# A change to a kernel

A Trainium2 kernel in raw Bass. Each change is traced through the code before it is run; then its result is given, and at the end why.

## The inputs

From the reference program:

~~~python
D_MODEL = 1024
BATCH = 1
SEQ = 256
DEPTH = 2
N_A_LAYERS = DEPTH // 2
N_B_LAYERS = DEPTH - N_A_LAYERS
NSA_HEADS = 16
NSA_KV_HEADS = 4
NSA_GROUP = NSA_HEADS // NSA_KV_HEADS
HEAD_DIM = 64
CMP_BLOCK = 32
CMP_STRIDE = 16
SEL_BLOCK = 64
SEL_TOP_N = 16
WINDOW = 512
PHI_HIDDEN = 256
NSA_Q_W = NSA_HEADS * HEAD_DIM
NSA_KV_W = NSA_KV_HEADS * HEAD_DIM
NSA_IN_W = NSA_Q_W + 6 * NSA_KV_W + 3 * NSA_HEADS
DIFF_HEADS = 8
DIFF_QK_DIM = 64
DIFF_V_DIM = 128
DIFF_Q_W = DIFF_HEADS * 2 * DIFF_QK_DIM
DIFF_V_W = DIFF_HEADS * DIFF_V_DIM
ROT_DIM = HEAD_DIM // 4
ROPE_THETA = 500000.0
FFN_DIM = 2752
CONV_WIDTH = 3
Q_BLOCK = 128
EPS = 1e-6
NEG = -1e30
FORCE = 1e4
kernel_name = "yoco_nsa_diffattn_convglu_trunk"
_drawn_inputs = setup_inputs
def setup_inputs(seed: int = 0) -> dict:
    key = jax.random.key(seed)
    ks = jax.random.split(key, 24)
    f32 = jnp.float32
    def nrm(k, shape, fan):
        return jax.random.normal(k, shape, f32) * (fan ** -0.5)
    def gain(k, shape):
        return 1.0 + 0.02 * jax.random.normal(k, shape, f32)
    NA, NB = N_A_LAYERS, N_B_LAYERS
    return {
        "x": jax.random.normal(ks[0], (BATCH, SEQ, D_MODEL), f32),
        "attn_norm_g": gain(ks[1], (DEPTH, D_MODEL)),
        "ffn_norm_g": gain(ks[2], (DEPTH, D_MODEL)),
        "nsa_w_in": nrm(ks[3], (NA, D_MODEL, NSA_IN_W), D_MODEL),
        "nsa_w_out": nrm(ks[4], (NA, NSA_Q_W, D_MODEL), NSA_Q_W),
        "nsa_phi_pe": 0.1 * jax.random.normal(ks[5], (NA, 2, CMP_BLOCK, HEAD_DIM), f32),
        "nsa_phi_w1": nrm(ks[6], (NA, 2, CMP_BLOCK * HEAD_DIM, PHI_HIDDEN), CMP_BLOCK * HEAD_DIM),
        "nsa_phi_b1": 0.02 * jax.random.normal(ks[7], (NA, 2, PHI_HIDDEN), f32),
        "nsa_phi_w2": nrm(ks[8], (NA, 2, PHI_HIDDEN, HEAD_DIM), PHI_HIDDEN),
        "kv_norm_g": gain(ks[9], (D_MODEL,)),
        "kv_w": nrm(ks[10], (D_MODEL, DIFF_Q_W + DIFF_V_W), D_MODEL),
        "diff_w_q": nrm(ks[11], (NB, D_MODEL, DIFF_Q_W), D_MODEL),
        "diff_lambda": 0.1 * jax.random.normal(ks[12], (NB, 4, DIFF_QK_DIM), f32),
        "diff_subln_g": gain(ks[13], (NB, DIFF_V_DIM)),
        "diff_w_out": nrm(ks[14], (NB, DIFF_V_W, D_MODEL), DIFF_V_W),
        "ffn_w_in": nrm(ks[15], (DEPTH, D_MODEL, 2 * FFN_DIM), D_MODEL),
        "ffn_conv_w": nrm(ks[16], (DEPTH, CONV_WIDTH, 2 * FFN_DIM), CONV_WIDTH),
        "ffn_conv_b": 0.02 * jax.random.normal(ks[17], (DEPTH, 2 * FFN_DIM), f32),
        "ffn_w_out": nrm(ks[18], (DEPTH, FFN_DIM, D_MODEL), FFN_DIM),
        "final_norm_g": gain(ks[19], (D_MODEL,)),
    }
def setup_inputs(seed=0):
    import zlib
    import numpy as np
    out = dict(_drawn_inputs(seed))
    spreads = {}
    factors = {'attn_norm_g': 3.997,
     'nsa_phi_b1': 5.357,
     'kv_norm_g': 4.29,
     'diff_subln_g': 22.225,
     'final_norm_g': 8.031,
     'ffn_norm_g': 2.855,
     'ffn_conv_b': 3.061}
    for name, (base, spread) in spreads.items():
        noise = np.random.default_rng([zlib.crc32(name.encode()), seed]).standard_normal(out[name].shape)
        drawn = base * np.exp(spread * noise) if base else spread * noise
        out[name] = jnp.asarray(drawn.astype(out[name].dtype))
    for name, factor in factors.items():
        out[name] = (out[name] * factor).astype(out[name].dtype)
    return out
~~~

## The kernel

This version passes the check below. Parts that the changes do not touch are left out, as marked.

~~~python
import math
from contextlib import ExitStack
import numpy as np
import concourse.bass as bass
from concourse import mybir
F32 = mybir.dt.float32
F32R = mybir.dt.float32r
BF16 = mybir.dt.bfloat16
I32 = mybir.dt.int32
ALU = mybir.AluOpType
ACT = mybir.ActivationFunctionType
AX = mybir.AxisListType
P = 128
D, S = 1024, 256
TT = S // P
KT = D // P
HEADS, KVH, GROUP, HD = 16, 4, 4, 64
CMP_BLOCK, CMP_STRIDE = 32, 16
NCMP = S // CMP_STRIDE - 1
CP = NCMP + 1
PHI = 256
DH, DV = 8, 128
ROT = HD // 4
FFN = 2752
NJ = -(-FFN // P)
LAST = FFN - (NJ - 1) * P
assert NJ % 2 == 0 and 2 * LAST == P
LAM_INIT = 0.8 - 0.6 * math.exp(-0.3)
# ... lines 29 to 34 stand in the diff
GROUPS = [("cmp", 2 * KV_W), ("q", 6 * HD), ("q", 5 * HD), ("q", 5 * HD + 3 * HEADS), ("k", 2 * KV_W), ("v", 2 * KV_W)]
Q_HEAD0 = [0, 0, 6, 11]
Q_HEADS = [0, 6, 5, 5]
NG = len(GROUPS)
W = 2048
NPRM = 8
OW = D + NPRM
C_A, N_A = 0, 2 * NG
C_WO, N_WO = C_A + N_A, 4
C_F0 = C_WO + N_WO
C_KV, N_KV = C_F0 + NJ, 8
C_DQ, N_DQ = C_KV + N_KV, 4
C_DO, N_DO = C_DQ + N_DQ, 4
C_F1 = C_DO + N_DO
N_PHI = 2
O_AG, O_FG, O_KG, O_SG = 0, 2 * KT, 4 * KT, 5 * KT
# ... lines 51 to 60 left out
def width_of(s):
    return 4 * GROUPS[s // 2][1] if s < N_A else W
def stage_of(s):
# ... lines 64 to 70 stand in the diff
hid_z hid_z2 hid_w hid_y hid_t hid_ready hidT_bank hidT_ready kcmp_bank kcmp_ready vcmp_bank vcmp_ready
cmp_scores cmp_masked cmp_max cmp_shift cmp_exp cmp_sum cmp_recip cmp_gate cmp_valid cmp_p cmpT_bank cmpT_ready
scores negmax probs recip factor scaled_p pT_bank pT_act pT_dve oT_bank oT_hi oT_lo
x_new u_bank u_part u_sum conv0 gate1 val1 gate2 val2 silu prod a_hi a_lo
dk_bank dk_act dk_dve dq_bank dq_act dq_dve
# ... lines 76 to 82 stand in the diff
            return ctx.enter_context(nc.sbuf_tensor(name, shape, dt))
        sem = {n: ctx.enter_context(nc.semaphore(n)) for n in SEMS}
        stage_full = [sem["stage0_full"], sem["stage1_full"]]
        stage_out_full = [sem["stage_out0_full"], sem["stage_out1_full"]]
        x = sb("x", [P, TT, D])
# ... lines 88 to 100 left out
        hB_hi = sb("hB_hi", [P, KT, S], F32R)
# ... lines 102 to 112 left out
        stat = sb("stat", [P, 660])
        gates = sb("gates", [P, TT, HEADS, 3])
        rope_t = sb("rope_t", [P, 2, TT, 8, ROT])
        psA = ctx.enter_context(nc.psum_tensor("psA", [P, 4, 512], F32))
        psT = ctx.enter_context(nc.psum_tensor("psT", [P, 2, 512], F32))
        psO = ctx.enter_context(nc.psum_tensor("psO", [P, 2, 512], F32))
# ... lines 119 to 130 left out
        squares = arena[:, 2048:4096].rearrange("p (t c) -> p t c", t=TT)
# ... lines 132 to 144 left out
        vcmp = tokB_flat[:, 0:HEADS * HD].rearrange("p (h d) -> p h d", h=HEADS)
        xs = tokB_flat.rearrange("p (t c) -> p t c", t=TT)
        o_tok = tokB_flat.rearrange("p (t h d) -> p t h d", t=TT, h=DH)
# ... lines 148 to 153 stand in the diff
        newton = stat[:, 610:610 + TT]
        eps = stat[:, 612:613]
        warm = stat[:, 613:614]
        nmx = stat[:, 72:136].rearrange("p (u c) -> p u c", c=4)
        den = stat[:, 136:200].rearrange("p (u c) -> p u c", c=4)
        rec = stat[:, 200:264].rearrange("p (u c) -> p u c", c=4)
        fac = stat[:, 264:328].rearrange("p (u c) -> p u c", c=4)
        cmx = stat[:, 328:360].rearrange("p (t h) -> p t h", t=TT)
        csum = stat[:, 360:392].rearrange("p (t h) -> p t h", t=TT)
        crec = stat[:, 392:424].rearrange("p (t h) -> p t h", t=TT)
        cfac = stat[:, 424:456].rearrange("p (t h) -> p t h", t=TT)
        gz = stat[:, 456:552].rearrange("p (t c) -> p t c", t=TT)
        lam2 = stat[:, 552:554]
# ... lines 167 to 180 left out
        def rsqrt(eng, m, t, out, step, before, done, fused=True):
            n = before
            eng.tensor_scalar(out.bitcast(I32), m.bitcast(I32), -0.5, float(0x5F3759DF), ALU.mult, ALU.add).then_inc(sem[step], 1)
            for it in range(3):
                eng.wait_ge(sem[step], n + 1)
                if fused:
# ... lines 187 to 190 left out
                    eng.scalar_tensor_tensor(out, t, 1.5, out, ALU.add, ALU.mult).then_inc(sem[step if it < 2 else done], 1)
# ... lines 192 to 197 left out
                eng.tensor_scalar(t, t, -0.5, 1.5, ALU.mult, ALU.add).then_inc(sem[step], 1)
                eng.wait_ge(sem[step], n + 4)
                eng.tensor_tensor(out, out, t, ALU.mult).then_inc(sem[step if it < 2 else done], 1)
# ... lines 201 to 205 left out
        def heads_rstd(eng, h0, nh, step, done, n=0, fused=True):
# ... lines 207 to 231 left out
        def _(sp):
# ... lines 233 to 246 left out
            for s in range(N_A):
                w4 = width_of(s)
                if s == 0:
                    for i in range(4):
                        sp.dma_start(stage[:, 0, i * w4 // 4:(i + 1) * w4 // 4], a_groups[0][i]).then_inc(
                            sem[("piece0_in", "piece1_in", "piece2_in", "stage0_full")[i]], 16)
                    for t in range(TT):
                        sp.dma_start(x[:, t, D // 2:D], a_x[1, t]).then_inc(sem["xr_in"], 16)
# ... lines 255 to 260 left out
                if s == 2:
                    sp.dma_start(cols[:, O_PE:NCOL], a_cols[:, O_PE:NCOL]).then_inc(sem["params_in"], 16)
                    sp.dma_start(cmask[:, :], a_mask).then_inc(sem["mask_in"], 16)
                if 3 <= s < 11:
                    i = s - 3
                    cs = slice(i % 4 * 512, (i % 4 + 1) * 512)
                    sp.dma_start((phi_k1, phi_v1)[i // 4][:, cs], a_phi[1 + 2 * (i // 4)][:, cs]).then_inc(sem[("phi_k_in", "phi_v_in")[i // 4]], 16)
# ... lines 268 to 273 left out
            def load_ffn(layer, first):
                f0 = layer * NJ
                for j in range(2):
                    load_main(first + j, a_ffn_in[layer, j], W)
                    if layer:
                        sp.wait_ge(sem["out_lo"], f0 + j - 1)
                    sp.dma_start(stage_out[:, j, :], a_ffn_out[layer, j]).then_inc(stage_out_full[j], 16)
                with sp.Fori(f0, f0 + NJ - 3, 2) as n:
                    for b in range(2):
                        sp.wait_ge(sem["in_lo"], n + (first - f0 + b + 1))
                        sp.dma_start(stage[:, b, :], ffn_in[2 + b:][n]).then_inc(stage_full[b], 16)
                        sp.wait_ge(sem["out_lo"], n + (b + 1))
                        sp.dma_start(stage_out[:, b, :], ffn_out[2 + b:][n]).then_inc(stage_out_full[b], 16)
            load_ffn(0, C_F0)
            for i in range(N_KV + N_DQ):
                load_main(C_KV + i, a_dq[i - 4] if 4 <= i < 8 else a_kv[i if i < 4 else i - N_DQ], W)
            for i in range(N_DO):
                load_main(C_DO + i, a_do[i], W)
            sp.wait_ge(sem["dk_bank"], 4)
# ... lines 293 to 302 stand in the diff
            cmask2 = cmask[:, :].unsqueeze(1).to_broadcast([P, 2, P])
            def three(out, xh, xl, wh, wl, start, stop):
                mm(out, xh, wh, start=start, stop=False)
                mm(out, xh, wl, start=False, stop=False)
                return mm(out, xl, wh, start=False, stop=stop)
# ... lines 308 to 310 left out
            def xT_part(src, t, ks):
                for k in ks:
                    last = pe_.transpose(free_banks[k // 2][:, (k % 2 * TT + t) * P:(k % 2 * TT + t + 1) * P],
# ... lines 314 to 331 stand in the diff
                        wait_chunk(s0 + half)
                    slot = (s0 + half) % 2
                    wh = win_hi[:, slot, 0:k_tiles * width].rearrange("p (k c) -> p k c", k=k_tiles)
                    wl = win_lo[:, slot, 0:k_tiles * width].rearrange("p (k c) -> p k c", k=k_tiles)
                    for k in range(k_tiles):
                        kk = half * k_tiles + k
# ... lines 338 to 340 left out
                        if h_waits is not None:
                            pe_.wait_ge(sem["xT_hi"], h_waits + kk + 1)
                            pe_.wait_ge(sem["xT_lo"], h_waits + kk + 1)
# ... lines 344 to 348 left out
                    last.then_inc(sem["in_used"], 1)
                    if half == 0 and between is not None:
                        between()
            def out_project(s0, h_hi, h_lo, h_waits, per_chunk, mid=None):
                for c in range(4):
# ... lines 354 to 357 left out
                    for t in range(TT):
                        for k in range(2):
                            kk = 2 * c + k
                            for n in range(2):
# ... lines 362 to 368 stand in the diff
                    last.then_inc(sem["in_used"], 1)
            def ffn(layer, first):
# ... lines 371 to 373 left out
                def up(j, b, h_waits=None, halves=True):
# ... lines 375 to 377 left out
                    for g in range(2):
                        for k in range(KT):
                            if h_waits is not None and g == 0:
                                pe_.wait_ge(sem["xT_hi"], h_waits + max(k + 1, 2))
                                pe_.wait_ge(sem["xT_lo"], h_waits + max(k + 1, 2))
                            cs = slice(k * 2 * P + g * P, k * 2 * P + g * P + P)
                            o = (psT, psO)[g][:, b, :]
                            if halves:
# ... lines 386 to 388 left out
                                for k2 in (k - 1, k):
                                    cs = slice(k2 * 2 * P + g * P, k2 * 2 * P + g * P + P)
# ... lines 391 to 397 left out
                    last.then_inc(sem["in_used"], 1)
                def up_last():
# ... lines 400 to 403 left out
                    for k in range(KT):
                        cs = slice(k * P, (k + 1) * P)
                        o = psT[:, 1, 0:S]
                        before = mm(o, win_hi[:, slot, cs], hA_hi[:, k, :], start=k == 0, stop=False)
                        mm(o, win_hi[:, slot, cs], hA_lo[:, k, :], start=False, stop=False)
                        last = mm(o, win_lo[:, slot, cs], hA_hi[:, k, :], start=False, stop=k == KT - 1)
                    before.then_inc(sem["u_bank"], 1)
                    last.then_inc(sem["in_used"], 1)
                def down(j, b, start, stop):
                    pe_.wait_ge(sem["a_lo"], j + (f0 + 1))
                    pe_.wait_ge(sem["out_lo"], j + (f0 + 1))
                    for t in range(TT):
# ... lines 416 to 422 stand in the diff
                up(1, 1)
                down(0, 0, True, False)
# ... lines 425 to 618 left out
            for y in range(2):
                nsa_pv(len(UNITS) // 2 - 1, y)
            out_project(C_WO, hB_hi, hB_lo, 0, 2 * TT)
# ... lines 622 to 628 stand in the diff
                    xT_part(x, t, (2 * b, 2 * b + 1))
            def dk_transposes():
                pe_.wait_ge(sem["rope_done"], 4 + 2)
                pe_.wait_ge(sem["xT_hi"], 4 * KT)
                pe_.wait_ge(sem["xT_lo"], 4 * KT)
# ... lines 634 to 713 left out
            def heads_T(b):
# ... lines 715 to 719 left out
                for kk in range(2):
                    for t in range(TT):
                        last = pe_.transpose(free_banks[b][:, (kk * TT + t) * P:(kk * TT + t + 1) * P], o_tok[:, t, 2 * b + kk, :], ident[:, :])
# ... lines 723 to 728 left out
            out_project(C_DO, hB_hi, hB_lo, 2 * KVH * TT, 1, next_heads)
            xsT(2)
            ffn(1, C_F1)
# ... lines 732 to 738 stand in the diff
            pool.memset(eps, EPS).then_inc(sem["eps_ready"], 1)
            norm(0)
            norm(2)
# ... lines 742 to 746 left out
        def _(act):
            def split_piece(s, i):
                cs = slice(i * width_of(0) // 4, (i + 1) * width_of(0) // 4)
# ... lines 750 to 753 left out
                act.activation(win_hi[:, s, cs], stage[:, s, cs], ACT.Copy).then_inc(sem["in_hi" if i % 2 else "first_hi"], 1)
            def split(s, halves=(0, 1)):
                n, w = stage_of(s), width_of(s)
                act.wait_ge(sem["in_used"], s - 1)
                for h in halves:
                    act.wait_ge(stage_full[n % 2], 16 * (n // 2 + 1))
                    cs = slice(h * w // 2, (h + 1) * w // 2)
                    act.activation(win_hi[:, s % 2, cs], stage[:, n % 2, cs], ACT.Copy).then_inc(sem["in_hi"], 1)
            def h_hi(dst, off, inst, lo_done=0, ks=range(KT)):
                for k in ks:
                    if k % 2 == 0:
                        act.wait_ge(sem["xT_bank"], 4 * inst + k // 2 + 1)
                        if lo_done:
# ... lines 767 to 794 stand in the diff
                def split_in(j, b, h):
                    slot = (first + b) % 2
                    if h == 0:
                        act.wait_ge(stage_full[slot], 8 * j + (16 * (stage_of(first + b) // 2 + 1) - 8 * b))
                        act.wait_ge(sem["in_used"], j + (first - 1))
                    act.activation(win_hi[:, slot, h * W // 2:(h + 1) * W // 2], stage[:, slot, h * W // 2:(h + 1) * W // 2],
                                   ACT.Copy).then_inc(sem["in_hi"], 1)
                def split_out(j, b, wait=True):
                    act.wait_ge(stage_out_full[b], 8 * j + (8 * f0 + 16 - 8 * b))
                    if wait:
                        act.wait_ge(sem["out_used"], j + (f0 - 1))
                    act.activation(wout_hi[:, b, :], stage_out[:, b, 0:D], ACT.Copy).then_inc(sem["out_hi"], 1)
                def step(j, b, split_next=True, split_wout=True, halves=True):
# ... lines 808 to 810 left out
                    for g in range(2):
                        if g == 1:
                            act.wait_ge(sem["in_used"], j + (first + 1))
                        src = (psT, psO)[g][:, b, 0:S]
                        if halves:
                            act.activation(u_part[:, g, :], (psT, psO)[g][:, b, S:2 * S], ACT.Copy).then_inc(sem["u_part"], 1)
# ... lines 817 to 821 left out
                        act.activation(conv[:, b, g, :], src, ACT.Identity,
                                       bias=prm[:, b, 4 * g + 3:4 * g + 4], scale=prm[:, b, 4 * g + 2:4 * g + 3]).then_inc(sem["conv0"], 1)
# ... lines 824 to 828 left out
                    if not (isinstance(j, int) and j + f0 < 2):
                        act.wait_ge(sem["out_used"], j + (f0 - 1))
                    act.activation(act_hi[:, b, :], prod[:, b, :], ACT.Copy).then_inc(sem["a_hi"], 1)
                    if split_wout:
                        split_out(j + 1, 1 - b, not (isinstance(j, int) and j + 1 + f0 < 2))
                def last_step():
                    act.wait_ge(sem["in_used"], first + NJ)
                    act.wait_ge(sem["conv_params"], f0 + NJ)
                    act.wait_ge(sem["prod"], f0 + NJ - 1)
                    act.activation(conv[:, 1, 0, :], psT[:, 1, 0:S], ACT.Identity, bias=prm[:, 1, 3:4], scale=prm[:, 1, 2:3]).then_inc(sem["conv0"], 2)
# ... lines 839 to 841 left out
                    act.wait_ge(sem["out_used"], f0 + NJ - 2)
                    for h, done in enumerate(("last_hi", "out_hi")):
                        cs = slice(h * D // 2, (h + 1) * D // 2)
# ... lines 845 to 885 left out
                        act.wait_ge(sem["rstd"], 1)
                    act.wait_ge(sem["in_used"], c + 1)
# ... lines 888 to 922 left out
            act.wait_ge(sem["in_used"], N_A)
            act.activation(vals_nsa[:, 1, :, :, :].rearrange("p y g d -> p (y g d)"), psA[:, 3, :], ACT.Copy, scale=rstd[:, 1:2]).then_inc(sem["proj_act"], 1)
            def exps(u, t, pre, waits_free, banks=None):
# ... lines 926 to 929 left out
                for e in range(2):
                    for y in range(2):
                        act.activation(probs[:, u % 2, e, y, 0:nk], banks[:, e, y * S:y * S + nk], ACT.Exp,
                                       bias=nmx[:, u, 2 * e + y:2 * e + y + 1],
                                       accum_out=den[:, u, 2 * e + y:2 * e + y + 1]).then_inc(sem[pre + "probs"], 1)
# ... lines 935 to 938 left out
            def nsa_rest(u):
# ... lines 940 to 944 left out
                act.activation(pT[:, (u // 2) % 2, 0:2 * nb, 2 * m2, :], psT[:, 0, 0:2 * nb * P].rearrange("p (i q) -> p i q", q=P),
                               ACT.Copy).then_inc(sem["pT_act"], 1)
            def oT_hi(w):
                g, t = w // TT, w % TT
                act.wait_ge(sem["oT_bank"], w + 1)
                act.activation(hB_hi[:, 2 * g:2 * g + 2, t * P:(t + 1) * P], psO[:, w % 2, 0:S].rearrange("p (m q) -> p m q", m=2),
                               ACT.Copy).then_inc(sem["oT_hi"], 2)
            def copy_vcmp(rs):
                for r in rs:
                    act.activation(vcmp[:, r:HEADS:8, :], psO[:, 1, 0:KVH * HD].rearrange("p (g d) -> p g d", g=KVH)[:, r // 4:KVH:2], ACT.Copy,
                                   scale=rowmask[:, r:r + 1]).then_inc(sem["vcmp_ready"], 1)
# ... lines 956 to 959 left out
            act.activation(hid_b, hid_a, ACT.Tanh, scale=math.sqrt(2 / math.pi)).then_inc(sem["hid_t"], 1)
            nsa_rest(1)
            act.wait_ge(sem["hidT_bank"], 1)
            act.activation(hidT.rearrange("p t c -> p (t c)"), psO[:, 1, 0:128], ACT.Copy, scale=0.5).then_inc(sem["hidT_ready"], 1)
            act.activation(hidTv.rearrange("p t g r c -> p (t g) r c"),
                           psO[:, 1, 128:256].rearrange("p (x c) -> p x c", c=CP).unsqueeze(2).to_broadcast([P, 2 * KVH, 8, CP]),
                           ACT.Copy, scale=0.5).then_inc(sem["hidT_ready"], 1)
# ... lines 967 to 974 left out
            act.activation(cmp_p, cmp_s, ACT.Exp, scale=SCALE).then_inc(sem["cmp_exp"], 1)
# ... lines 976 to 981 left out
            act.activation(cmp_pT.rearrange("p t b q -> p (t b q)"), psO[:, 1, :], ACT.Copy).then_inc(sem["cmpT_ready"], 1)
            for u in range(4, NU):
# ... lines 984 to 990 left out
                if u in (6, 8, 10, 12):
                    split(C_WO + (u - 6) // 4, ((u - 6) // 2 % 2,))
# ... lines 993 to 1003 stand in the diff
            for c in range(12):
                g = c // 2
                if c % 2:
                    act.wait_ge(sem["in_used"], C_KV + c + 1)
                    for t in range(TT):
                        bank = psA[:, 2 * (g % 2) + t, :]
                        r = rstd[:, t:t + 1]
                        if g < 4:
                            dst = tokA if g < 2 else tokB
                            last = act.activation(dst[:, t, 8 * (g % 2):8 * (g % 2) + 8, :], bank.rearrange("p (h d) -> p h d", d=HD),
                                                  ACT.Copy, scale=r)
                        elif t == 1:
                            last = act.activation(vals[:, t, (g - 4) * 512:(g - 3) * 512], bank, ACT.Copy, scale=r)
                    last.then_inc(sem["proj_act"], 1)
                if c == 6:
                    for i in range(0, 4, 2):
                        act.wait_ge(sem["dk_bank"], i + 1)
                        act.activation(keysT[:, i * 512:(i + 1) * 512], free_banks[i], ACT.Copy).then_inc(sem["dk_act"], 1)
                    act.wait_ge(sem["lam_sum"], 2)
                    act.activation(lame, lam2, ACT.Exp).then_inc(sem["lam_exp"], 1)
                if c == 8:
                    for i in range(0, 4, 2):
                        act.wait_ge(sem["dq_bank"], i + 1)
                        act.activation(qrT[:, 2 * i:2 * i + 2, :].rearrange("p m q -> p (m q)"), free_banks[i], ACT.Copy, scale=SCALE).then_inc(sem["dq_act"], 1)
# ... lines 1028 to 1033 left out
            def head_squares(u):
                hp, t = u // TT, u % TT
                for e in range(2):
                    h = 2 * hp + e
                    act.wait_ge(sem["do_ready"], 2 * u + e + 1)
                    act.activation(arena[:, 3072 + (2 * u + e) * P:3072 + (2 * u + e + 1) * P], o_tok[:, t, h, :], ACT.Square,
                                   accum_out=sq_sub[:, t * DH + h:t * DH + h + 1]).then_inc(sem["do_sq"], 1)
            for u in range(ND):
# ... lines 1042 to 1045 left out
                if u in (1, 3):
                    split(C_DO + 1, (u // 2,))
            def heads_hi(b):
                act.wait_ge(sem["oT2_bank"], b + 1)
                act.activation(hB_hi[:, 2 * b:2 * b + 2, :].rearrange("p m q -> p (m q)"), free_banks[b], ACT.Copy,
                               scale=gain(O_SG, 0)).then_inc(sem["oT_hi"], 1)
            heads_hi(0)
            head_squares(ND - 2)
            head_squares(ND - 1)
            heads_hi(1)
            split(C_DO + 2)
# ... lines 1057 to 1068 stand in the diff
            def split(s, halves=(0, 1)):
                n, w = stage_of(s), width_of(s)
                for h in halves:
                    cs = slice(h * w // 2, (h + 1) * w // 2)
                    dve.wait_ge(sem["in_hi"], 2 * s + h + 1)
                    last = dve.tensor_tensor(win_lo[:, s % 2, cs], stage[:, n % 2, cs], win_hi[:, s % 2, cs].bitcast(F32), sub)
                    if h == 1:
                        last.then_inc(sem["in_lo"], 1)
            def split_piece(s, i):
                cs = slice(i * width_of(0) // 4, (i + 1) * width_of(0) // 4)
                dve.wait_ge(sem["in_hi" if i % 2 else "first_hi"], 2 * s + i // 2 + 1)
                dve.tensor_tensor(win_lo[:, s, cs], stage[:, s, cs], win_hi[:, s, cs].bitcast(F32), sub).then_inc(
                    sem["in_lo" if i == 3 else "first_lo"], 1)
            n_hi = [0]
            n_newton = [0]
            n_y = [0]
            def h_lo(dst, src_hi, off, ks=range(KT)):
                for k in ks:
                    n_hi[0] += 1
                    dve.wait_ge(sem["xT_hi"], n_hi[0] + n_hi[0] % 2)
                    dve.scalar_tensor_tensor(dst[:, k, :], free_banks[k // 2][:, (k % 2) * S:(k % 2 + 1) * S], gain(off, k),
                                             src_hi[:, k, :].bitcast(F32), ALU.mult, sub).then_inc(sem["xT_lo"], 1)
            n_rope = [0]
            def rope(src, dst, nh):
# ... lines 1093 to 1099 left out
                    dve.tensor_tensor(t2[:, :, :, a * half:(a + 1) * half], src[:, :, :, (1 - a) * half:(2 - a) * half], sn,
                                      ALU.mult).then_inc(sem["rope_t2"], 1)
                dve.wait_ge(sem["rope_t1"], n_rope[0])
# ... lines 1103 to 1137 stand in the diff
                    slot = (first + b) % 2
                    dve.wait_ge(sem["in_hi"], 2 * j + (2 * first + h + 1))
                    cs = slice(h * W // 2, (h + 1) * W // 2)
                    last = dve.tensor_tensor(win_lo[:, slot, cs], stage[:, slot, cs], win_hi[:, slot, cs].bitcast(F32), sub)
                    if h == 1:
                        last.then_inc(sem["in_lo"], 1)
                def split_out(j, b):
                    dve.wait_ge(sem["out_hi"], j + (f0 + 1))
                    dve.tensor_tensor(wout_lo[:, b, :], stage_out[:, b, 0:D], wout_hi[:, b, :].bitcast(F32), sub).then_inc(sem["out_lo"], 1)
                def take_params(j, b):
                    dve.wait_ge(stage_out_full[b], 8 * j + (8 * f0 + 16 - 8 * b))
                    dve.tensor_copy(prm[:, b, :], stage_out[:, b, D:OW]).then_inc(sem["conv_params"], 1)
                def tap(b, g, k, wait, done, halves):
                    wait()
                    src = u_sum[:, g, :] if halves else (psT, psO)[g][:, b, 0:S]
                    dve.scalar_tensor_tensor(conv[:, b, g, k:S], src[:, 0:S - k], prm[:, b, 4 * g + 2 - k:4 * g + 3 - k],
                                             conv[:, b, g, k:S], ALU.mult, ALU.add).then_inc(sem[done], 1)
                def add_parts(j, b, g):
                    dve.wait_ge(sem["u_part"], 2 * j + (2 * layer * (NJ - 3) + g - 1))
                    dve.tensor_tensor(u_sum[:, g, :], (psT, psO)[g][:, b, 0:S], u_part[:, g, :], ALU.add).then_inc(sem["u_sum"], 1)
# ... lines 1158 to 1178 left out
                def last_step():
                    taps = [prm[:, 1, k:k + 1] for k in range(2)]
                    for k, done in ((1, "gate1"), (2, "gate2")):
                        dve.wait_ge(sem["conv0" if k == 1 else "gate1"], 2 * (f0 + NJ) if k == 1 else f0 + NJ)
                        dve.scalar_tensor_tensor(conv[:, 1, 0, k:S], psT[:, 1, 0:S - k], taps[2 - k], conv[:, 1, 0, k:S],
                                                 ALU.mult, ALU.add).then_inc(sem[done], 1)
# ... lines 1185 to 1190 left out
                    for h, (ready, count) in enumerate((("last_hi", layer + 1), ("out_hi", f0 + NJ))):
                        cs = slice(h * D // 2, (h + 1) * D // 2)
                        dve.wait_ge(sem[ready], count)
                        last = dve.tensor_tensor(wout_lo[:, 1, cs], stage_out[:, 1, cs], wout_hi[:, 1, cs].bitcast(F32), sub)
# ... lines 1195 to 1203 stand in the diff
                split_in(1, 1, 1)
                split_out(0, 0)
# ... lines 1206 to 1223 left out
            dve.wait_ge(sem["square"], TT)
            dve.memset(blocks[:, :, :, :, NCMP:CP], 0.0).then_inc(sem["zero"], 1)
            for c in range(N_A):
                g = c // 2
                kind, width = GROUPS[g]
                if c % 2 and kind != "v":
                    dve.wait_ge(sem["in_used"], c + 1)
# ... lines 1231 to 1276 left out
            dve.wait_ge(sem["in_used"], N_A)
            dve.wait_ge(sem["rstd"], 1)
# ... lines 1279 to 1327 left out
            dve.tensor_scalar(hid_b, hid_a, 0.044715, 1.0, ALU.mult, ALU.add).then_inc(sem["hid_w"], 1)
# ... lines 1329 to 1332 left out
            dve.scalar_tensor_tensor(hid, hid_b, 1.0, hid, ALU.add, ALU.mult).then_inc(sem["hid_ready"], 1)
# ... lines 1334 to 1336 left out
            for e in range(2):
                dve.tensor_copy(kcT[e * 64:e * 64 + 64, e, :, :].rearrange("p g c -> p (g c)"), psO[e * 64:e * 64 + 64, 0, 0:64]).then_inc(sem["kcmp_ready"], 1)
# ... lines 1339 to 1343 left out
            dve.tensor_tensor(cmp_s, psO[:, 0, :].rearrange("p (t h c) -> p t h c", t=TT, h=HEADS), mk, ALU.add).then_inc(sem["cmp_masked"], 1)
# ... lines 1345 to 1352 left out
            dve.tensor_reduce(csum, cmp_p, AX.X, ALU.add).then_inc(sem["cmp_sum"], 1)
            dve.wait_ge(sem["cmp_sum"], 1)
            dve.reciprocal(crec, csum).then_inc(sem["cmp_recip"], 1)
# ... lines 1356 to 1364 left out
            for u in range(4, NU):
# ... lines 1366 to 1372 left out
                if u >= NU - 2:
                    split(C_WO, (u - (NU - 2),))
            oT_lo(NU // 2 - 2)
            oT_lo(NU // 2 - 1)
# ... lines 1377 to 1384 stand in the diff
            ND = DH // 2 * TT
            def mix_probs(u):
# ... lines 1387 to 1390 left out
                for e in range(2):
                    p0 = probs[:, u % 2, 0, e, 0:nk]
                    dve.scalar_tensor_tensor(p0, probs[:, u % 2, 1, e, 0:nk], fac[:, u, e:e + 1], p0, ALU.mult, ALU.add).then_inc(sem["dmixed"], 1)
            for c in range(12):
                g = c // 2
                if c % 2:
                    dve.wait_ge(sem["in_used"], C_KV + c + 1)
                    if g < 4:
                        dst = tokA if g < 2 else tokB
                        dve.wait_ge(sem["proj_act"], NG + g + 1)
                        dve.sem_inc(sem["proj_dve"], 1)
# ... lines 1402 to 1408 stand in the diff
                        dve.wait_ge(sem["dk_bank"], i + 1)
                        dve.tensor_copy(keysT[:, i * 512:(i + 1) * 512], free_banks[i]).then_inc(sem["dk_dve"], 1)
                if c == 10:
# ... lines 1412 to 1414 left out
                    dve.tensor_scalar(neg_lam, neg_lam, -LAM_INIT, None, ALU.add).then_inc(sem["lam_ready"], 1)
                    dve.wait_ge(sem["lam_ready"], 1)
                    for u in range(2):
                        maxima(u, u, "d", (psT, psO)[u][:, :, :])
# ... lines 1419 to 1427 left out
            def out_heads(u):
                hp, t = u // TT, u % TT
                dve.wait_ge(sem["do_bank"], u + 1)
                dve.tensor_copy(o_tok[:, t, 2 * hp:2 * hp + 2, :].rearrange("p h d -> p (h d)"), psO[:, u % 2, 0:2 * DV]).then_inc(sem["do_ready"], 2)
            def heads_lo(b):
                dve.wait_ge(sem["oT_hi"], 2 * KVH * TT + b + 1)
                dve.scalar_tensor_tensor(hB_lo[:, 2 * b:2 * b + 2, :].rearrange("p m q -> p (m q)"), free_banks[b], gain(O_SG, 0),
                                         hB_hi[:, 2 * b:2 * b + 2, :].rearrange("p m q -> p (m q)").bitcast(F32), ALU.mult, sub).then_inc(sem["oT_lo"], 1)
# ... lines 1436 to 1450 left out
            split(C_DO + 1)
# ... lines 1452 to 1454 left out
            scale_heads(dve, 3, "sub1_scaled")
            split(C_DO + 2)
# ... lines 1457 to 1470 stand in the diff
        k, n = w.shape
        return np.ascontiguousarray(w.reshape(k // P // per, per, P, n).transpose(0, 2, 1, 3).reshape(-1, P, per * n))
# ... lines 1473 to 1480 left out
    arrays["x_tiles"] = np.ascontiguousarray(i["x"].reshape(TT, P, 2, D // 2).transpose(2, 0, 1, 3))
# ... lines 1482 to 1538 left out
~~~

## The check

Each version is built for the chip and then run in the instruction-level simulator with its race detector on. The run must end, and the outputs must be finite and agree with the reference within bounds. A version can fail by a data race, a semaphore race, a deadlock, NaN or inf, wrong values, a read of memory that it has not written, or a refusal by the build. The simulator fills memory that was never written with NaN and refuses most reads of bytes that still belong to an earlier tile.

## Change 1, to the kernel above

~~~diff
--- before.py
+++ after.py
@@ -29,6 +29,11 @@
 LAM_OUT = 1 - LAM_INIT
 EPS = 1e-6
 OUT_PIECES = [slice(a, b) for a, b in ((0, 384), (384, D))]
+OUT_DVE, OUT_ACT = slice(0, 640), slice(640, D)
+SQUARES = {0: 0, 1: TT, 2: 3 * TT, 3: 4 * TT, 4: 6 * TT}
+ROOTS = {1: 0, 3: 1, 4: 2}
+X_NEW = {1: 0, 2: 1, 3: 2, 4: 3}
+HALVES = [slice(0, D // 2), slice(D // 2, D)]
 NEG = -1e30
 SCALE = HD ** -0.5
 KV_W = KVH * HD
@@ -64,7 +69,7 @@
     return s if s < C_WO else s + N_PHI
 SEMS = """x0_in x1_in xr_in piece0_in piece1_in piece2_in first_hi first_lo gains_in params_in ident_in mask_in identb_ready final_in stage0_full stage1_full stage_out0_full stage_out1_full phi_used
 in_hi in_lo in_used out_hi last_hi out_lo out_used conv_params
-newton norm_step xT_bank xT_hi xT_lo square mean_sq eps_ready root rstd scaled_dve scaled_act y_ready
+newton norm_step xT_bank xT_hi xT_lo square mean_sq eps_ready mean0 root rstd rstd_t scaled_dve scaled_act y_ready
 proj_act proj_dve rope_t1 rope_t2 rope_done gate_z gate_e gate_e1 gates_ready
 pair_T pair_act pair_dve blocks_ready zero phi_k_in phi_v_in
 qT_bank qT_act qT_dve kT_bank kT_act kT_dve
@@ -76,7 +81,7 @@
 lam_prod lam_sum lam_exp lam_diff lam_ready
 dscores dnegmax dprobs drecip dfactor dmixed dT_bank dT_ready do_bank do_sq do_ready
 sub0_step sub0_rstd sub0_scaled sub1_step sub1_rstd sub1_scaled oT2_bank
-x_gain out0_ready out1_ready stored""".split()
+x_gain x_gain1 out0_ready out1_ready out1b_ready stored stored1""".split()
 def build(nc, a_x, a_cols, a_ident, a_mask, a_groups, a_phi, a_wo, a_ffn_in, a_ffn_out, a_kv, a_dq, a_do, a_final, a_out):
     with ExitStack() as ctx:
         def sb(name, shape, dt=F32):
@@ -148,6 +153,8 @@
         final_g = tokA_flat[:, 0:D]
         vals_nsa = vals[:, :, 0:2 * KV_W].rearrange("p t (y g d) -> p t y g d", y=2, g=KVH)
         ssq = stat[:, 0:TT]
+        ssqh = stat[:, 8:8 + 2 * TT]
+        mean0 = stat[:, 12:12 + TT]
         ms = stat[:, 2:2 + TT]
         rstd = stat[:, 4:4 + TT]
         root = stat[:, 6:6 + TT]
@@ -293,10 +300,12 @@
             sp.dma_start(final_g, a_final).then_inc(sem["final_in"], 16)
             load_ffn(1, C_F1)
             for i, cs in enumerate(OUT_PIECES):
-                for t in range(TT):
-                    sp.wait_ge(sem[("out0_ready", "out1_ready")[t]], i + 1)
-                    sp.dma_start(a_out[t][:, cs], x[:, t, cs]).then_inc(sem["stored"], 16)
-            sp.wait_ge(sem["stored"], 16 * len(OUT_PIECES) * TT)
+                sp.wait_ge(sem["out0_ready"], i + 1)
+                sp.dma_start(a_out[0][:, cs], x[:, 0, cs]).then_inc(sem["stored"], 16)
+            sp.wait_ge(sem["out1_ready"], 1)
+            sp.dma_start(a_out[1][:, OUT_DVE], x[:, 1, OUT_DVE]).then_inc(sem["stored"], 16)
+            sp.wait_ge(sem["stored"], 16 * (len(OUT_PIECES) + 1))
+            sp.wait_ge(sem["stored1"], 16)
         @block.tensor
         def _(pe_):
             mm = pe_.matmul
@@ -314,18 +323,18 @@
                                          src[:, t, k * P:(k + 1) * P], ident[:, :])
                     if t == TT - 1 and k % 2 == 1:
                         last.then_inc(sem["xT_bank"], 1)
-            def stay_warm(n, w, h):
+            def stay_warm(n, out, w, h):
                 for _ in range(n):
-                    mm(psO[:, 1, 0:h.shape[-1]], w, h, start=True, stop=True)
+                    mm(out, w, h, start=True, stop=True)
             def xsT(n):
-                stay_warm(16, hB_hi[:, 0, 0:P], hB_hi[:, 0, :])
+                stay_warm(16, psO[:, 1, 0:S], hB_hi[:, 0, 0:P], hB_hi[:, 0, :])
                 for t in range(TT):
                     pe_.wait_ge(sem["scaled_dve"], TT * (n - 1) + t + 1)
                     xT_part(xs, t, range(KT // 2))
-                for b in range(2, 4):
-                    for t in range(TT):
-                        pe_.wait_ge(sem["scaled_act"], TT * (n - 1) + t + 1)
-                        xT_part(xs, t, (2 * b, 2 * b + 1))
+                    pe_.wait_ge(sem["scaled_act"], TT * (n - 1) + t + 1)
+                    xT_part(xs, t, range(KT // 2, KT))
+                    if t == 0:
+                        stay_warm(10, psA[:, 0, 0:S], hB_hi[:, 0, 0:P], hB_hi[:, 0, :])
             def project(s0, h_hi, h_lo, out, width, k_tiles, h_waits=None, between=None, early=None):
                 for half in range(2):
                     if s0 + half > 1:
@@ -362,7 +371,7 @@
                                 cs = slice(k * D + n * 512, k * D + n * 512 + 512)
                                 last = three(psA[:, 2 * t + n, :], h_hi[:, kk, t * P:(t + 1) * P], h_lo[:, kk, t * P:(t + 1) * P],
                                              win_hi[:, slot, cs], win_lo[:, slot, cs], kk == 0, kk == KT - 1)
-                                if kk == KT - 1 and (t, n) in ((0, 1), (1, 0)):
+                                if kk == KT - 1 and t + n < 2:
                                     last.then_inc(sem["y_ready"], 1)
                         if t == 0 and mid is not None:
                             mid(c)
@@ -416,7 +425,7 @@
                         for n in range(2):
                             last = three(psA[:, 2 * t + n, :], act_hi[:, b, t * P:(t + 1) * P], act_lo[:, b, t * P:(t + 1) * P],
                                          wout_hi[:, b, n * 512:(n + 1) * 512], wout_lo[:, b, n * 512:(n + 1) * 512], start, stop)
-                            if stop and (t, n) in ((0, 1), (1, 0)):
+                            if stop and t + n < 2:
                                 last.then_inc(sem["y_ready"], 1)
                     last.then_inc(sem["out_used"], 1)
                 up(0, 0, KT * (1 if layer == 0 else 4), halves=False)
@@ -622,7 +631,7 @@
             xsT(1)
             ffn(0, C_F0)
             for t in range(TT):
-                pe_.wait_ge(sem["x_new"], TT + t + 1)
+                pe_.wait_ge(sem["x_new"], 2 * TT * X_NEW[2] + 2 * t + 2)
                 xT_part(x, t, range(KT // 2))
             for b in range(2, 4):
                 for t in range(TT):
@@ -732,7 +741,7 @@
         @block.gpsimd
         def _(pool):
             def norm(n):
-                pool.wait_ge(sem["square"], TT * (n + 1))
+                pool.wait_ge(sem["square"], SQUARES[n] + TT)
                 pool.tensor_scalar(ms, ssq, 1.0 / D, EPS, ALU.mult, ALU.add).then_inc(sem["mean_sq"], 1)
                 pool.wait_ge(sem["mean_sq"], n // 2 + 1)
                 rsqrt(pool, ms, newton, rstd, "norm_step", 12 * (n // 2), "rstd", fused=False)
@@ -767,28 +776,35 @@
                             act.wait_ge(sem["xT_lo"], lo_done + k + 2)
                     act.activation(dst[:, k, :], free_banks[k // 2][:, (k % 2) * S:(k % 2 + 1) * S], ACT.Copy,
                                    scale=gain(off, k)).then_inc(sem["xT_hi"], 1)
-            def norm(n, wait_x, roots=None):
-                if roots == 0:
-                    act.wait_ge(sem["eps_ready"], 1)
-                if roots is not None:
-                    act.activation(warm, eps, ACT.Sqrt)
+            def norm(n, wait_x):
                 for t in range(TT):
                     wait_x(t)
                     act.activation(squares[:, t, :], x[:, t, :], ACT.Square, accum_out=ssq[:, t:t + 1]).then_inc(sem["square"], 1)
-                    if roots is not None:
-                        act.wait_ge(sem["square"], TT * n + t + 1)
-                        act.activation(root[:, t:t + 1], ssq[:, t:t + 1], ACT.Sqrt, bias=eps, scale=1.0 / D).then_inc(sem["root"], 1)
-            def normalise(n, wait_x):
-                norm(n, wait_x, n // 2)
-                act.wait_ge(sem["rstd"], n + 1)
+            def square_halves(n, t):
+                for h in range(2):
+                    act.wait_ge(sem["x_new"], 2 * TT * X_NEW[n] + 2 * t + h + 1)
+                    act.activation(squares[:, t, HALVES[h]], x[:, t, HALVES[h]], ACT.Square,
+                                   accum_out=ssqh[:, 2 * t + h:2 * t + h + 1]).then_inc(sem["square"], 1)
+            def root_of(n, t):
+                act.wait_ge(sem["square"], SQUARES[n] + 2 * t + 2)
+                act.wait_ge(sem["mean0"], TT * ROOTS[n] + t + 1)
+                act.activation(root[:, t:t + 1], ssqh[:, 2 * t + 1:2 * t + 2], ACT.Sqrt, bias=mean0[:, t:t + 1], scale=1.0 / D).then_inc(sem["root"], 1)
+            def normalise(n):
+                if n == 1:
+                    act.wait_ge(sem["eps_ready"], 1)
+                act.activation(warm, eps, ACT.Sqrt)
                 for t in range(TT):
-                    act.activation(xs[:, t, D // 2:D], x[:, t, D // 2:D], ACT.Copy, scale=rstd[:, t:t + 1]).then_inc(sem["scaled_act"], 1)
+                    square_halves(n, t)
+                    root_of(n, t)
+                for t in range(TT):
+                    act.wait_ge(sem["rstd_t"], TT * ROOTS[n] + t + 1)
+                    act.activation(xs[:, t, HALVES[1]], x[:, t, HALVES[1]], ACT.Copy, scale=rstd[:, t:t + 1]).then_inc(sem["scaled_act"], 1)
             def x_in(t):
                 act.wait_ge(sem[f"x{t}_in"], 16)
                 act.wait_ge(sem["xr_in"], 16 * TT)
             def x_new(n):
                 def f(t):
-                    act.wait_ge(sem["x_new"], TT * n + t + 1)
+                    act.wait_ge(sem["x_new"], 2 * TT * X_NEW[n] + 2 * t + 2)
                 return f
             def ffn(layer, first, normalise):
                 f0 = layer * NJ
@@ -993,11 +1009,11 @@
             oT_hi(NU // 2 - 1)
             split(C_WO + 2)
             split(C_WO + 3)
-            ffn(0, C_F0, lambda: normalise(1, x_new(0)))
+            ffn(0, C_F0, lambda: normalise(1))
             h_hi(hA_hi, O_KG, 2)
-            norm(2, x_new(1))
+            norm(2, x_new(2))
             h_hi(hB_hi, O_AG + KT, 2, 2 * KT)
-            act.wait_ge(sem["rstd"], 3)
+            act.wait_ge(sem["rstd"], 2)
             def free_diff(u):
                 if u >= 2:
                     act.wait_ge(sem["dT_bank"], u - 1)
@@ -1057,12 +1073,20 @@
             heads_hi(2)
             split(C_DO + 3)
             heads_hi(3)
-            ffn(1, C_F1, lambda: normalise(3, x_new(2)))
-            norm(4, x_new(3), 2)
+            ffn(1, C_F1, lambda: normalise(3))
+            act.activation(warm, eps, ACT.Sqrt)
+            for t in range(TT):
+                square_halves(4, t)
+                root_of(4, t)
             act.wait_ge(sem["x_gain"], 1)
-            act.wait_ge(sem["rstd"], 5)
+            act.wait_ge(sem["rstd_t"], TT * ROOTS[4] + 1)
             for cs in OUT_PIECES:
                 act.activation(x[:, 0, cs], xs[:, 0, cs], ACT.Copy, scale=rstd[:, 0:1]).then_inc(sem["out0_ready"], 1)
+            act.wait_ge(sem["x_gain1"], 1)
+            act.wait_ge(sem["rstd_t"], TT * ROOTS[4] + 2)
+            act.activation(x[:, 1, OUT_ACT], xs[:, 1, OUT_ACT], ACT.Copy, scale=rstd[:, 1:2]).then_inc(sem["out1b_ready"], 1)
+            act.wait_ge(sem["out1b_ready"], 1)
+            act.dma_start(a_out[1][:, OUT_ACT], x[:, 1, OUT_ACT]).then_inc(sem["stored1"], 16)
         @block.vector
         def _(dve):
             sub = ALU.subtract
@@ -1103,35 +1127,48 @@
                 dve.wait_ge(sem["rope_t2"], 2 * n_rope[0])
                 dve.tensor_tensor(dst[:, :, :, 0:ROT], t1, t2, ALU.add).then_inc(sem["rope_done"], 1)
                 dve.wait_ge(sem["rope_done"], n_rope[0])
-            def add_y(done, count):
-                n_y[0] += 2
-                dve.wait_ge(sem["y_ready"], n_y[0] - 1)
-                dve.tensor_tensor(x[:, 0, :], psA[:, 0:2, :].rearrange("p n c -> p (n c)"), x[:, 0, :], ALU.add).then_inc(sem["x_new"], 1)
-                dve.wait_ge(sem["y_ready"], n_y[0])
-                dve.tensor_tensor(x[:, 1, 0:512], psA[:, 2, :], x[:, 1, 0:512], ALU.add)
-                dve.wait_ge(sem[done], count)
-                dve.tensor_tensor(x[:, 1, 512:D], psA[:, 3, :], x[:, 1, 512:D], ALU.add).then_inc(sem["x_new"], 1)
-            def newton_done():
-                n_newton[0] += 1
+            def add_y(n, t, h, done, count):
+                i = 2 * t + h
+                if i < 3:
+                    dve.wait_ge(sem["y_ready"], 3 * X_NEW[n] + i + 1)
+                else:
+                    dve.wait_ge(sem[done], count)
+                dve.tensor_tensor(x[:, t, HALVES[h]], psA[:, i, :], x[:, t, HALVES[h]], ALU.add).then_inc(sem["x_new"], 1)
+            def newton_done(count=1):
+                n_newton[0] += count
                 dve.wait_ge(sem["newton"], n_newton[0])
-            def rstd_of_root(n, roots):
-                dve.wait_ge(sem["square"], TT * (n + 1))
-                dve.tensor_scalar(ms, ssq, 1.0 / D, EPS, ALU.mult, ALU.add).then_inc(sem["newton"], 1)
+            def first_mean(n, t):
+                dve.wait_ge(sem["square"], SQUARES[n] + 2 * t + 1)
+                dve.tensor_scalar(mean0[:, t:t + 1], ssqh[:, 2 * t:2 * t + 1], 1.0 / D, EPS, ALU.mult, ALU.add).then_inc(sem["mean0"], 1)
+            def rstd_of_root(n, t):
+                m, r, s_ = ms[:, t:t + 1], rstd[:, t:t + 1], newton[:, t:t + 1]
+                dve.wait_ge(sem["square"], SQUARES[n] + 2 * t + 2)
+                dve.wait_ge(sem["mean0"], TT * ROOTS[n] + t + 1)
+                dve.scalar_tensor_tensor(m, ssqh[:, 2 * t + 1:2 * t + 2], 1.0 / D, mean0[:, t:t + 1], ALU.mult, ALU.add).then_inc(sem["newton"], 1)
+                dve.wait_ge(sem["root"], TT * ROOTS[n] + t + 1)
+                dve.reciprocal(r, root[:, t:t + 1]).then_inc(sem["newton"], 1)
+                newton_done(2)
+                dve.scalar_tensor_tensor(s_, r, -0.5, r, ALU.mult, ALU.mult).then_inc(sem["newton"], 1)
                 newton_done()
-                dve.wait_ge(sem["root"], TT * (roots + 1))
-                dve.reciprocal(rstd, root).then_inc(sem["newton"], 1)
+                dve.tensor_tensor(s_, s_, m, ALU.mult).then_inc(sem["newton"], 1)
                 newton_done()
-                dve.scalar_tensor_tensor(newton, rstd, -0.5, rstd, ALU.mult, ALU.mult).then_inc(sem["newton"], 1)
-                newton_done()
-                dve.tensor_tensor(newton, newton, ms, ALU.mult).then_inc(sem["newton"], 1)
-                newton_done()
-                dve.scalar_tensor_tensor(rstd, newton, 1.5, rstd, ALU.add, ALU.mult).then_inc(sem["rstd"], 1)
-                dve.wait_ge(sem["rstd"], n + 1)
-            def normalise(n, chunks):
-                add_y("in_used", chunks)
-                rstd_of_root(n, n // 2)
-                for t in range(TT):
-                    dve.tensor_scalar(xs[:, t, 0:D // 2], x[:, t, 0:D // 2], rstd[:, t:t + 1], None, ALU.mult).then_inc(sem["scaled_dve"], 1)
+                dve.scalar_tensor_tensor(r, s_, 1.5, r, ALU.add, ALU.mult).then_inc(sem["rstd_t"], 1)
+                dve.wait_ge(sem["rstd_t"], TT * ROOTS[n] + t + 1)
+            def scale_x(t):
+                dve.tensor_scalar(xs[:, t, HALVES[0]], x[:, t, HALVES[0]], rstd[:, t:t + 1], None, ALU.mult).then_inc(sem["scaled_dve"], 1)
+            def normalise(n, split_first, chunks):
+                split_first(0)
+                add_y(n, 0, 0, "in_used", chunks)
+                add_y(n, 0, 1, "in_used", chunks)
+                split_first(1)
+                first_mean(n, 0)
+                add_y(n, 1, 0, "in_used", chunks)
+                add_y(n, 1, 1, "in_used", chunks)
+                rstd_of_root(n, 0)
+                first_mean(n, 1)
+                scale_x(0)
+                rstd_of_root(n, 1)
+                scale_x(1)
             def ffn(layer, first, normalise):
                 f0 = layer * NJ
                 def split_in(j, b, h):
@@ -1195,9 +1232,7 @@
                     last.then_inc(sem["out_lo"], 1)
                     dve.wait_ge(sem["a_hi"], f0 + NJ)
                     dve.tensor_tensor(act_lo[0:LAST, 1, :], prod[0:LAST, 1, :], act_hi[0:LAST, 1, :].bitcast(F32), sub).then_inc(sem["a_lo"], 1)
-                split_in(0, 0, 0)
-                split_in(0, 0, 1)
-                normalise()
+                normalise(lambda h: split_in(0, 0, h))
                 h_lo(hA_lo, hA_hi, O_FG + layer * KT)
                 take_params(0, 0)
                 split_in(1, 1, 0)
@@ -1377,8 +1412,10 @@
             split(C_WO + 1)
             split(C_WO + 2)
             split(C_WO + 3)
-            ffn(0, C_F0, lambda: normalise(1, C_WO + N_WO))
-            add_y("out_used", NJ)
+            ffn(0, C_F0, lambda f: normalise(1, f, C_WO + N_WO))
+            for t in range(TT):
+                for h in range(2):
+                    add_y(2, t, h, "out_used", NJ)
             h_lo(hA_lo, hA_hi, O_KG)
             split(C_KV + 1)
             h_lo(hB_lo, hB_hi, O_AG + KT)
@@ -1402,7 +1439,7 @@
                         v8 = dst[:, :, 8 * (g % 2):8 * (g % 2) + 8, :]
                         rope(v8, v8, 8)
                     else:
-                        dve.wait_ge(sem["rstd"], 3)
+                        dve.wait_ge(sem["rstd"], 2)
                         dve.tensor_scalar(vals[:, 0, (g - 4) * 512:(g - 3) * 512], psA[:, 2 * (g % 2), :], rstd[:, 0:1], None, ALU.mult).then_inc(sem["proj_dve"], 1)
                 if c == 6:
                     for i in range(1, 4, 2):
@@ -1457,14 +1494,23 @@
             heads_lo(2)
             split(C_DO + 3)
             heads_lo(3)
-            ffn(1, C_F1, lambda: normalise(3, C_DO + N_DO))
+            ffn(1, C_F1, lambda f: normalise(3, f, C_DO + N_DO))
             dve.wait_ge(sem["final_in"], 16)
-            add_y("out_used", 2 * NJ)
-            dve.wait_ge(sem["x_new"], 3 * TT + 1)
+            def add_last(t, h):
+                add_y(4, t, h, "out_used", 2 * NJ)
+            add_last(0, 0)
+            add_last(0, 1)
+            dve.wait_ge(sem["x_new"], 2 * TT * X_NEW[4] + 2)
             dve.tensor_tensor(xs[:, 0, :], x[:, 0, :], final_g, ALU.mult).then_inc(sem["x_gain"], 1)
-            rstd_of_root(4, 2)
-            for cs in OUT_PIECES:
-                dve.scalar_tensor_tensor(x[:, 1, cs], x[:, 1, cs], rstd[:, 1:2], final_g[:, cs], ALU.mult, ALU.mult).then_inc(sem["out1_ready"], 1)
+            first_mean(4, 0)
+            add_last(1, 0)
+            add_last(1, 1)
+            rstd_of_root(4, 0)
+            first_mean(4, 1)
+            dve.wait_ge(sem["x_new"], 2 * TT * X_NEW[4] + 4)
+            dve.tensor_tensor(xs[:, 1, OUT_ACT], x[:, 1, OUT_ACT], final_g[:, OUT_ACT], ALU.mult).then_inc(sem["x_gain1"], 1)
+            rstd_of_root(4, 1)
+            dve.scalar_tensor_tensor(x[:, 1, OUT_DVE], x[:, 1, OUT_DVE], rstd[:, 1:2], final_g[:, OUT_DVE], ALU.mult, ALU.mult).then_inc(sem["out1_ready"], 1)
 def _layout(i):
     f = np.float32
     def ktiles(w, per):
~~~

### Trace

1. Hunks in order.
 - Constants `OUT_DVE`/`OUT_ACT` (0:640, 640:1024), `SQUARES`, `ROOTS`, `X_NEW`, `HALVES`.
 - Five new semaphores: `mean0 rstd_t x_gain1 out1b_ready stored1`.
 - `stat` columns: `ssqh` 8:12, `mean0` 12:14.
 - SP stores: two pieces of token tile 0, one of tile 1, plus a wait on `stored1`.
 - PE: `stay_warm` takes its output; `xsT` goes tile by tile, with 10 warm matmuls into `psA` bank 0; `y_ready` fires three times per projection; one `x_new` wait renumbered.
 - Pool: `square` wait renumbered.
 - ACT: `square_halves`, `root_of`, `normalise`, the final scaling, one DMA.
 - DVE: `add_y` per bank, `first_mean`, per-tile `rstd_of_root`, `scale_x`, interleaved `split_first`, `rstd` waits 3 to 2, the tail.

2. Semaphore total: counting `SEMS` by line gives 19+8+15+9+7+6+12+12+12+13+6+5+11+7+7 = 149. The Trainium skill (NeuronCore overview) gives the 256 on the core, of which some are reserved, so there is likely room, as far as the printed lines show.

3. `y_ready`. `t + n < 2` holds for (0,0), (0,1), (1,0): three per projection, with four projections (WO, FFN0, DO, FFN1). The waits are `3 * X_NEW[n] + i + 1`: n=1 waits 1,2,3; n=2 waits 4,5,6; n=3 waits 7,8,9; n=4 waits 10,11,12. (1,1) instead carries `in_used` or `out_used`, and `i == 3` waits on that: `C_WO + N_WO`, NJ, `C_DO + N_DO`, 2*NJ. No matmul gets both increments. Is bank 0 complete at the first increment? In `out_project` the increment sits under `kk == KT - 1`, the last k for (0,0), on the third matmul of `three`. So yes.

4. Bank conflict: DVE now reads bank 0 while PE still writes bank 1, then bank 1 while PE writes bank 2. The PSUM page forbids two engines on one bank and quadrant; these are different banks. A later PE write to a bank that DVE still reads would be the danger. The new `stay_warm(10, psA[:, 0, 0:S], ...)` runs after `scaled_dve` >= 1 in `xsT(1)`. Its increment comes from `scale_x(0)`. `add_y(n,0,0)` raises `x_new`, ACT squares after it, and DVE's `first_mean` waits on that square, so completion of the bank 0 read is ordered by semaphores and not by issue order alone. `down` later overwrites bank 0 from the same PE queue with `start`.

5. Does `psA` bank 0 overlap `free_banks`, which holds the tile-0 transposes at that moment? The definition is left out, but `heads_T` transposes into `free_banks` inside `out_project` via `mid`, while all four `psA` banks accumulate. Eight banks exist, so `free_banks` must lie in `psT`/`psO`. The warm matmul's cleared bits stay in its own bank. It reads `hB_hi`, which the earlier 16 warm matmuls read too, and the next printed writer is far downstream. Closed.

6. `xT_bank` order in `xsT`: increments only at t=1 with k odd, so k=1,3,5,7 give four in the same order as `h_hi` and `h_lo` expect. The waits `TT*(n-1)+t+1` are 1,2 then 3,4, and `scaled_dve` and `scaled_act` each give two per call.

7. `x_new`: four per `add_y` set. `4*X_NEW[n]+2t+h+1`: n=1 gives 1..4, n=3 gives 9..12, n=4 gives 13..16. `x_new(2)` waits 6 and 8; PE waits 6 and 8. All agree, and 8 also frees the `psA` banks before the KV projection.

8. `square`: increments 2 (n=0), 4, 2, 4, 4, cumulative starts 0,2,6,8,12, equal to `SQUARES`. Pool waits 2 and 8. `rstd` is now raised by Pool alone, 1 then 2; the changed waits are 2. `mean0` and `root`: two per root, bases 0,2,4 through `ROOTS`. `rstd_t` likewise; SP does not use it.

9. `newton`: the `m` write and the reciprocal each increment, and `newton_done(2)` covers both before `r` is read; two more follow. Four increments, counter up by four. The last operation raises `rstd_t` and is waited. Arithmetic: mean0 = s0/D+EPS, root = sqrt(s1/D + mean0), m = s1/D + mean0, r(1.5 - 0.5 r² m). Correct.

10. Deadlock in `normalise(1)`? DVE: `split_first(0)`, two adds, `split_first(1)`, `first_mean(0)`, two adds, `rstd_of_root(0)`. ACT `root_of(n,0)` needs `mean0`, which sits behind `split_first(1)`, which needs `in_hi` from ACT's second half split. ACT's `ffn` start is left out, but the earlier DVE did both splits before any `add_y`, while ACT's normalise waited for `x_new`; so ACT issues both splits first. `first_mean(1)` needs square 5 (2+2+1), sent after `root_of(0)`, which DVE does not block. No cycle.

11. Who else uses `stat` 8:14? The printed views leave 8:72 open and some definitions (`sq_sub`, `lame`, `neg_lam`) are left out. The new columns are live only within norms 1, 3 and 4, each writing before reading. A diff-attention statistic placed there would be live only between norm 2 and the DO projection, so it would not meet them. This cannot be settled for every unseen name; nothing printed conflicts.

12. Reuse hazards. ACT rewrites `ssqh` at n=3 after waiting `x_new` 9, behind DVE's waits on `mean0` and `newton`. DVE rewrites `mean0` after having waited for `root`, whose instruction read it. `rstd` column 1 changes while ACT may read column 0: disjoint bytes. `squares` tile 0 starts one matmul group earlier than before; the pending t=1 matmuls were already concurrent with that write, so no new operand is exposed by the printed lines.

13. Tail. DVE: adds (0,0), (0,1), waits 14, writes `xs[:,0]`, `first_mean(4,0)` at square 13, adds, `rstd_of_root(4,0)`, `first_mean(4,1)` at 15, `xs[:,1,640:]` after 16, `rstd_of_root(4,1)`. ACT's order is square, root, square, root, then `x_gain` and `rstd_t` 5, then `x_gain1` and 6: no cycle. ACT writes x[:,1,640:] after DVE's read (`x_gain1`); DVE writes x[:,1,0:640] after square 16. Disjoint.

14. Stores: SP sends 384, 640 and 640 columns; `stored` needs 16*3 = 48, and exactly three DMAs raise it. ACT waits `out1b_ready` for its own write before its DMA, which is legal HWDGE from ACT by the DMA page, and SP waits `stored1` 16. Columns 640 + 384 fill tile 1.

15. Weighing: the riskiest new access is the warm matmul into `psA` bank 0, closed by `pe_.wait_ge(sem["scaled_dve"], TT * (n - 1) + t + 1)` behind the x_new/square chain. The remaining doubt is the hidden `stat` views and hidden waits. A pass is forecast.

Verdict before the run: it passes the check (chance of passing: 88 in 100).

### Result

The version passed the check.

## Why change 1 passed

A near version failed with a semaphore race:

~~~text
SemaphoreRace: SP (I-243) waits for semaphore $245 out1_ready >= 1, which can be met by DVE (I-5370) (incremented it to 1) and also by Activation (I-4069) (incremented it to 2): on hardware the wait may pass after either.
~~~

From that version to this one:

~~~diff
--- before.py
+++ after.py
@@ -82,5 +82,5 @@
 dscores dnegmax dprobs drecip dfactor dmixed dT_bank dT_ready do_bank do_sq do_ready
 sub0_step sub0_rstd sub0_scaled sub1_step sub1_rstd sub1_scaled oT2_bank
-x_gain x_gain1 out0_ready out1_ready stored stored1""".split()
+x_gain x_gain1 out0_ready out1_ready out1b_ready stored stored1""".split()
 def build(nc, a_x, a_cols, a_ident, a_mask, a_groups, a_phi, a_wo, a_ffn_in, a_ffn_out, a_kv, a_dq, a_do, a_final, a_out):
     with ExitStack() as ctx:
@@ -1085,6 +1085,6 @@
             act.wait_ge(sem["x_gain1"], 1)
             act.wait_ge(sem["rstd_t"], TT * ROOTS[4] + 2)
-            act.activation(x[:, 1, OUT_ACT], xs[:, 1, OUT_ACT], ACT.Copy, scale=rstd[:, 1:2]).then_inc(sem["out1_ready"], 1)
-            act.wait_ge(sem["out1_ready"], 2)
+            act.activation(x[:, 1, OUT_ACT], xs[:, 1, OUT_ACT], ACT.Copy, scale=rstd[:, 1:2]).then_inc(sem["out1b_ready"], 1)
+            act.wait_ge(sem["out1b_ready"], 1)
             act.dma_start(a_out[1][:, OUT_ACT], x[:, 1, OUT_ACT]).then_inc(sem["stored1"], 16)
         @block.vector
~~~

The easiest place to break is the last token tile, which two engines finish. DVE scales its first 640 columns and raises `out1_ready`, on which SP waits for >= 1 before storing them. ACT scales `OUT_ACT`, waits for its own write and stores that part itself.

What keeps this right is that ACT's activation ends in `.then_inc(sem["out1b_ready"], 1)`, followed by `act.wait_ge(sem["out1b_ready"], 1)`. Each of the two semaphores then has one producer, so SP's count of 1 can only mean that the DVE half is written.

In the near version ACT raised `out1_ready` as well and waited for 2. ACT waits only for `x_gain1` and the reciprocal root, neither of which implies that DVE's last scaling is complete, so either engine may increment first. The message says this: SP (I-243), waiting for `out1_ready >= 1`, can be met by DVE (I-5370) and also by Activation (I-4069). If ACT came first, SP could store columns that DVE had not yet scaled; no run shows that outcome. ACT's own wait for 2 was sound, since it needs both increments.

The rule is the checker's, stated in the message: a wait must not be satisfiable by different unordered increments.

On a chip. No chip run of this version is shown, and a pass in the simulator leaves that open.

The trace in hindsight. The forecast was right. Step 14 decided it, through `out1b_ready` for ACT's own write, `stored` at 16*3 = 48 and `stored1` at 16. It did not say that one shared counter would let ACT satisfy SP's wait, and step 15 ranked the warm matmul as the riskiest access instead.

Recounting gives 149 semaphores, `y_ready` waits 1 to 3, 4 to 6, 7 to 9 and 10 to 12, and `square` starts 0, 2, 6, 8 and 12.

Step 5 infers the place of `free_banks`, step 10 ACT's first splits, and step 11 the unseen `stat` names, all from left-out lines. The pass settles these doubts for the simulator only.

To carry over. When a change splits one tile's final write between two engines, check that each semaphore a store waits on is raised by one engine only, or that each increment the wait does not count is ordered after the wait or after the increments it counts.
